# A change to a kernel

A Trainium2 kernel in raw Bass. Each change is traced through the code before it is run; then its result is given, and at the end why.

## The inputs

From the reference program:

~~~python
D_MODEL = 1024
BATCH = 1
SEQ = 256
DEPTH = 1
DEC_BATCH = 8
DEC_SEQ = 16
PAST_LEN = 128
CHUNK = 64
D_RNN = D_MODEL
N_LRU_BLOCKS = 16
LRU_BLOCK = D_RNN // N_LRU_BLOCKS
CONV_WIDTH = 4
LRU_C = 8.0
MLP_CHUNK = 128
N_MLP_GROUPS = 4
MLP_GROUP_DIM = D_MODEL // 8
D_MLP = N_MLP_GROUPS * MLP_GROUP_DIM
SPLITS = (D_RNN, 2 * D_RNN, 2 * D_RNN + D_MLP, 2 * D_RNN + 2 * D_MLP, 2 * D_RNN + 2 * D_MLP + D_MODEL)
N_IN = 2 * D_RNN + 2 * D_MLP + 2 * D_MODEL
N_EXPERTS = 32
TOP_K = 4
D_EXPERT = D_MODEL
SWIGLU_LIMIT = 7.0
SWIGLU_ALPHA = 1.702
MOE_BLOCK = 128
RMS_EPS = 1e-6
LN_EPS = 1e-5
kernel_name = "hawk_gmlp_moe_streaming_step"
_drawn_inputs = setup_inputs
def setup_inputs(seed: int = 0) -> dict:
    key = jax.random.key(seed)
    ks = iter(jax.random.split(key, 40))
    def nrm(shape, scale):
        return jax.random.normal(next(ks), shape, jnp.float32) * scale
    u_a = jax.random.uniform(next(ks), (DEPTH, D_RNN), jnp.float32, minval=0.9, maxval=0.999)
    return {
        "x_prompt": nrm((BATCH, SEQ, D_MODEL), 1.0),
        "x_sample": nrm((DEC_BATCH, DEC_SEQ, D_MODEL), 1.0),
        "state_conv": nrm((DEPTH, DEC_BATCH, CONV_WIDTH - 1, D_RNN), 1.0),
        "state_h": nrm((DEPTH, DEC_BATCH, D_RNN), 0.5),
        "norm1_g": 1.0 + nrm((DEPTH, D_MODEL), 0.02),
        "w_in": nrm((DEPTH, D_MODEL, N_IN), D_MODEL ** -0.5),
        "conv_w": nrm((DEPTH, CONV_WIDTH, D_RNN), CONV_WIDTH ** -0.5),
        "conv_b": nrm((DEPTH, D_RNN), 0.01),
        "w_rg": nrm((DEPTH, N_LRU_BLOCKS, LRU_BLOCK, LRU_BLOCK), LRU_BLOCK ** -0.5),
        "b_rg": nrm((DEPTH, D_RNN), 0.01),
        "w_ig": nrm((DEPTH, N_LRU_BLOCKS, LRU_BLOCK, LRU_BLOCK), LRU_BLOCK ** -0.5),
        "b_ig": nrm((DEPTH, D_RNN), 0.01),
        "lru_lambda": jnp.log(u_a) - jnp.log1p(-u_a),
        "ln_v_g": 1.0 + nrm((DEPTH, D_MLP), 0.02),
        "ln_v_b": nrm((DEPTH, D_MLP), 0.01),
        "w_s": nrm((DEPTH, N_MLP_GROUPS, MLP_CHUNK, MLP_CHUNK), MLP_CHUNK ** -0.5),
        "b_s": 1.0 + nrm((DEPTH, N_MLP_GROUPS, MLP_CHUNK), 0.1),
        "w_proj_a": nrm((DEPTH, D_RNN, D_MODEL), D_RNN ** -0.5),
        "w_proj_b": nrm((DEPTH, D_MLP, D_MODEL), D_MLP ** -0.5),
        "w_out": nrm((DEPTH, D_MODEL, D_MODEL), D_MODEL ** -0.5),
        "norm2_g": 1.0 + nrm((DEPTH, D_MODEL), 0.02),
        "w_router": nrm((DEPTH, D_MODEL, N_EXPERTS), D_MODEL ** -0.5),
        "b_router": nrm((DEPTH, N_EXPERTS), 0.01),
        "w_gate_up": nrm((DEPTH, N_EXPERTS, D_MODEL, 2 * D_EXPERT), D_MODEL ** -0.5),
        "b_gate_up": nrm((DEPTH, N_EXPERTS, 2 * D_EXPERT), 0.01),
        "w_down": nrm((DEPTH, N_EXPERTS, D_EXPERT, D_MODEL), D_EXPERT ** -0.5),
        "b_down": nrm((DEPTH, N_EXPERTS, D_MODEL), 0.01),
        "final_norm_g": 1.0 + nrm((D_MODEL,), 0.02),
    }
def setup_inputs(seed=0):
    import zlib
    import numpy as np
    out = dict(_drawn_inputs(seed))
    spreads = {}
    factors = {'b_rg': 23.801,
     'b_ig': 15.854,
     'ln_v_g': 2.831,
     'ln_v_b': 4.607,
     'b_gate_up': 8.0,
     'b_down': 8.0,
     'final_norm_g': 9.685}
    for name, (base, spread) in spreads.items():
        noise = np.random.default_rng([zlib.crc32(name.encode()), seed]).standard_normal(out[name].shape)
        drawn = base * np.exp(spread * noise) if base else spread * noise
        out[name] = __import__('jax').numpy.asarray(drawn.astype(out[name].dtype))
    for name, factor in factors.items():
        out[name] = (out[name] * factor).astype(out[name].dtype)
    return out
~~~

## The kernel

This version passes the check below. Parts that the changes do not touch are left out, as marked.

~~~python
from contextlib import ExitStack
import concourse.bass as bass
from concourse import mybir
ALU = mybir.AluOpType
ACT = mybir.ActivationFunctionType
F32 = mybir.dt.float32
F32R = mybir.dt.float32r
BF16 = mybir.dt.bfloat16
I32 = mybir.dt.int32
U32 = mybir.dt.uint32
AX_X = mybir.AxisListType.X
P = 128
D = 1024
CB = D // P
# ... lines 15 to 17 left out
TT = T // P
# ... lines 19 to 23 left out
NE = 32
# ... lines 25 to 28 left out
UC = 512
MIX_RING = 2
MIX_SPLIT = 3
SLOTS = 64
RING_AT = (65536, 73728, 81920, 90112, 155648, 163840, 49152, 57344, 0, 24576, 8192, 32768, 16384, 40960, 139264, 147456)
RINGS = len(RING_AT)
# ... lines 35 to 50 left out
OVER_STEP = 2 * SLOTS
OVER_SLOTS = tuple((LOADS[LAST] + m_) % RINGS for m_ in range(EXP_U))
OVER_ROWS = 5
OVER_GROUP = 8
OVER_GROUPS = -(-(T * TOPK // (SLOTS + 1)) // OVER_GROUP)
OVER_N = OVER_GROUP * OVER_GROUPS + 1
COMBINE_BANKS = (4, 6, 4)
def strips(shape):
    w = NE if shape is WIDE else SLOTS
    owner = [x for width, x in shape for _ in range(width // w)]
    return [(w * i, w, x) for i, x in enumerate(owner)]
FAR = 1000.0
G1_R, CBIAS_R, BRG_R, BIG_R, LAM_R, CONVW_R = 0, 8, 16, 24, 32, 40
# ... lines 64 to 70 stand in the diff
    w_gate_up, b_gate_up, w_down, b_down, final_norm_g,
    y_prompt, y_sample, new_conv_prompt, new_h_prompt, new_conv_sample, new_h_sample, new_v_sample,
):
    base = (nc.sbuf_base + 31) // 32 * 32
    with ExitStack() as ctx:
        def at(name, offset, shape, dt=F32):
            return nc.alloc_sbuf_tensor_at(name, shape, dt, offset=base + offset)
        def sem(name):
            return ctx.enter_context(nc.semaphore(name))
        split_h = at("split_h", 0, [P, MIX_SPLIT, KB, UC], F32R)
        split_l = at("split_l", 24576, [P, MIX_SPLIT, KB, UC], F32R)
        raw = at("raw", 49152, [P, MIX_RING, KB, UC])
        wexp = [at(f"wexp{i}", offset, [P, 2 * D]) for i, offset in enumerate(RING_AT)]
# ... lines 84 to 95 left out
        xt = at("xt", 102400, [P, CB, P])
        g1 = at("g1", 106496, [P, 2, UC])
        u1 = at("u1", 110592, [P, 2, UC])
# ... lines 99 to 107 left out
        bias_hl = at("bias_hl", 114688, [2 * NE, 2 * D], F32R)
# ... lines 109 to 113 left out
        pos_q = at("pos_q", 180224, [P, TT, NE])
# ... lines 115 to 118 left out
        sel = at("sel", 174592, [2 * NE, P], F32R)
        gtab = at("gtab", 175104, [P, TT, NE, 2])
        gcol = at("gcol", 175872, [P, TT, 2, 2])
        tg = at("tg", 175936, [P, 2])
        gate_now = at("gate_now", 175968, [P, 1])
        pick = at("pick", 186880, [P, TT, P])
# ... lines 125 to 138 left out
        ident = at("ident", 210432, [P, P])
        iota_s = at("iota_s", 209920, [P, P])
        cols = at("cols", 210944, [P, N2_R])
        tri = at("tri", 211232, [P, P], BF16)
# ... lines 143 to 145 left out
        over_f = at("over_f", 100544, [1, OVER_N])
        gat = at("gat", 100736, [P, TT, NE])
        h0 = small[:, 0:64].rearrange("p (c b) -> p c b", b=ST)
        st8 = small[:, 64:128]
# ... lines 150 to 155 stand in the diff
        brb = at("brb", 101984, [P, NE])
        lg = at("lg", 106496, [P, TT, NE])
        lgr = at("lgr", 106880, [P, TT, NE])
        mx = at("mx", 107264, [P, TT, 8])
        ex = at("ex", 107392, [P, TT, NE])
        logits_q = at("logits_q", 107776, [P, T])
        mask = at("mask", 112128, [P, TT, NE], BF16)
        iota_p = at("iota_p", 98432, [P, P])
        gat_t = at("gat_t", 201728, [3 * NE, T], F32R)
        gat3 = at("gat3", 203264, [P, TT, 3, NE])
# ... lines 166 to 175 left out
        xn2 = at("xn2", 126976, [P, TT, D])
        squares = at("squares", 201728, [P, D])
        squares3 = at("squares3", 126976, [P, 2, UC])
# ... lines 179 to 182 left out
        n2c = small[:, 256:264]
        ps = ctx.enter_context(nc.psum_tensor("ps", [P, 8, 512], F32))
        x_loaded, rows_loaded = [sem(f"x_loaded{t}") for t in range(TT)], sem("rows_loaded")
        lruw_loaded, ws_loaded, ln_loaded = sem("lruw_loaded"), sem("ws_loaded"), sem("ln_loaded")
        late_loaded, y_loaded, bias_loaded = sem("late_loaded"), sem("y_loaded"), sem("bias_loaded")
        fnb_loaded = sem("fnb_loaded")
        mix_landed = [sem(f"mix_landed{i}") for i in range(MIX_RING)]
        exp_landed = [sem(f"exp_landed{i}") for i in range(RINGS)]
        high_done, low_done, unit_used = sem("high_done"), sem("low_done"), sem("unit_used")
        const_ready, pool_step, dve_step = sem("const_ready"), sem("pool_step"), sem("dve_step")
        zeroed = sem("zeroed")
        squared, rstd_in, rstd_out, xs_ready = sem("squared"), sem("rstd_in"), sem("rstd_out"), sem("xs_ready")
        rows_turned, rows_copied, xs_turned, xn_high, xn_ready = (
            sem("rows_turned"), sem("rows_copied"), sem("xs_turned"), sem("xn_high"), sem("xn_ready"))
        lam_in, lam_exp, lam_ln_in, lam_ln, lam_ready = (
            sem("lam_in"), sem("lam_exp"), sem("lam_ln_in"), sem("lam_ln"), sem("lam_ready"))
        z_ready, z_evac, conv_done = sem("z_ready"), sem("z_evac"), sem("conv_done")
        gates_mm, gates_read, decay_ready, mult_in, mult_ready, lru_ready, scanned = (
            sem("gates_mm"), sem("gates_read"), sem("decay_ready"), sem("mult_in"), sem("mult_ready"),
            sem("lru_ready"), sem("scanned"))
        vmix_read = sem("vmix_read")
        v_mm, v_read, ln_in, ln_out, v_ready = sem("v_mm"), sem("v_read"), sem("ln_in"), sem("ln_out"), sem("v_ready")
        ws_turned, ws_ready, vmix_mm, yb_ready = sem("ws_turned"), sem("ws_ready"), sem("vmix_mm"), sem("yb_ready")
        pb_mm, pb_read, pa_mm, mrg_ready, wo_mm, y_ready = (
            sem("pb_mm"), sem("pb_read"), sem("pa_mm"), sem("mrg_ready"), sem("wo_mm"), sem("y_ready"))
        st_packed, st_turned, st_ready = sem("st_packed"), sem("st_turned"), sem("st_ready")
        sq2, r2_in, r2_out, xn2_ready, y_turned, yt_ready, wr_loaded, wr_ready = (
            sem("sq2"), sem("r2_in"), sem("r2_out"), sem("xn2_ready"), sem("y_turned"), sem("yt_ready"),
            sem("wr_loaded"), sem("wr_ready"))
        logits_mm, top_ready, top_exp, mask_ready, pos_mm, post_mm, gat3_ready, gtab_ready = (
            sem("logits_mm"), sem("top_ready"), sem("top_exp"), sem("mask_ready"), sem("pos_mm"),
            sem("post_mm"), sem("gat3_ready"), sem("gtab_ready"))
        quarters_mm, quarters_ready = sem("quarters_mm"), sem("quarters_ready")
        gat_ready = sem("gat_ready")
        pick_ready, pick_used, sel_ready, sel_used = (
            sem("pick_ready"), sem("pick_used"), sem("sel_ready"), sem("sel_used"))
        order_ready, table_ready, column_ready, column_seen = (
            sem("order_ready"), sem("table_ready"), sem("column_ready"), sem("column_seen"))
        gathered, xt_ready, tg_ready, pick_tg_ready, out_ready, combined, y_added, gcol_ready = (
            sem("gathered"), sem("xt_ready"), sem("tg_ready"), sem("pick_tg_ready"), sem("out_ready"), sem("combined"),
            sem("y_added"), sem("gcol_ready"))
        wexp_used, gu_mm, clipped, up_clipped, silu_done, act_ready, act_turned, act_t_high, act_t_low = (
            sem("wexp_used"), sem("gu_mm"), sem("clipped"), sem("up_clipped"), sem("silu_done"), sem("act_ready"),
# ... lines 226 to 231 stand in the diff
            sem("sq3"), sem("r3_in"), sem("r3_out"), [sem(f"out_final{t}") for t in range(TT)], sem("stored"))
        def halves(w):
            return w.rearrange("o (h j p) n -> (o h) p j n", j=KB, p=P)
        win, wpa, wpb, wout = halves(w_in), halves(w_proj_a), halves(w_proj_b), halves(w_out)
        wgu = w_gate_up.rearrange("o e (k p) n -> (o e) k p n", p=P)
        wdn = w_down.rearrange("o e (m p k) n -> (o e) m p (k n)", k=2, p=P)
        def mix_unit(n):
            if n < PB_U:
                c = IN_CHUNKS[n // 2]
                return win[n % 2][:, :, c * UC:(c + 1) * UC]
            if n < PA_U:
                c = n - PB_U
                return wpb[0][:, :, c * UC:(c + 1) * UC]
            w, m = (wpa, n - PA_U) if n < WO_U else (wout, n - WO_U)
            return w[m % 2][:, :, m // 2 * UC:(m // 2 + 1) * UC]
# ... lines 247 to 250 left out
        def exp_slot(unit):
            return wexp[unit % RINGS][:]
        def wait_part(eng, ready, parts, k, i, unit):
            if i < parts - 1:
                eng.wait_ge(ready, (parts - 1) * k + i + 1)
            else:
                eng.wait_ge(unit_used, unit + 1)
# ... lines 258 to 260 left out
        def _(sp):
# ... lines 262 to 271 left out
            for n in range(MIX_U):
# ... lines 273 to 275 left out
                if n == PA_U:
                    sp.wait_ge(v_ready, 1)
                    sp.dma_start(new_v_sample.rearrange("o b s d -> (o b s) d"), v[:, 2, :]).then_inc(stored, 16)
# ... lines 279 to 282 left out
            sp.wait_ge(stored, 16)
# ... lines 284 to 297 left out
            sp.dma_start(new_conv_prompt.rearrange("o b k d -> (o b k) d"), state_out[0:3, :]).then_inc(stored, 16)
            sp.dma_start(new_conv_sample.rearrange("o b k d -> (o b k) d"), state_out[3:27, :]).then_inc(stored, 16)
            sp.dma_start(new_h_prompt.rearrange("o b d -> (o b) d"), state_out[27:28, :]).then_inc(stored, 16)
            sp.dma_start(new_h_sample.rearrange("o b d -> (o b) d"), state_out[28:36, :]).then_inc(stored, 16)
# ... lines 302 to 307 left out
            for n in range(RINGS, 2 * EXP_U):
                sp.wait_ge(wexp_used, n - RINGS + 1)
                sp.dma_start(exp_slot(n), exp_unit(n % 2, n // 2)).then_inc(exp_landed[n % RINGS], 16)
            sp.wait_ge(order_ready, 1)
            def load_pass(unit, later, ids, ring):
                for n in range(EXP_U * len(ids)):
                    m, x = n // len(ids), n % len(ids)
                    sp.wait_ge(wexp_used, later + (unit + n - ring(n) + 1))
                    sp.dma_start(exp_slot(unit + n), exp_unit(ids[x], m)).then_inc(exp_landed[(unit + n) % RINGS], 16)
# ... lines 317 to 329 left out
            for t, dst in ((0, y_prompt[:, 0:P, :].rearrange("o p d -> (o p) d")), (1, y_prompt[:, P:2 * P, :].rearrange("o p d -> (o p) d")),
                           (2, y_sample.rearrange("b s d -> (b s) d"))):
                sp.wait_ge(out_final[t], 1)
                sp.dma_start(dst, y[:, t, :]).then_inc(stored, 16)
            sp.wait_ge(stored, 8 * 16)
        @block.gpsimd
        def _(pool):
            step = [0]
            def link(ins):
                step[0] += 1
                ins.then_inc(pool_step, 1)
                pool.wait_ge(pool_step, step[0])
            link(pool.memset(ident[:], 0.0))
            pool.affine_select(out=ident[:], in_=ident[:], compare_op=ALU.not_equal, fill=1.0, base=0,
                               pattern=[[-1, P]], channel_multiplier=1).then_inc(const_ready, 1)
            pool.memset(lruw[:], 0.0).then_inc(zeroed, 1)
            pool.memset(ws_raw[:, 1], 0.0).then_inc(zeroed, 1)
            pool.memset(xpad[:, :, 0:CW - 1], 0.0).then_inc(const_ready, 1)
# ... lines 348 to 356 left out
            pool.dma_start(lng[:], ln_v_g.broadcast_to([P, DM])).then_inc(ln_loaded, 16)
            pool.dma_start(lnb[:], ln_v_b.broadcast_to([P, DM])).then_inc(ln_loaded, 16)
            pool.dma_start(bsb[:], b_s.broadcast_to([P, MG, P])).then_inc(ln_loaded, 16)
            link(pool.memset(tri[:], 1.0))
            link(pool.affine_select(out=tri[:], in_=tri[:], compare_op=ALU.is_gt, fill=0.0, base=0,
                                    pattern=[[1, P]], channel_multiplier=-1))
            link(pool.memset(ones_b[:], 1.0))
            for k in range(2):
                pool.wait_ge(ws_ready, k + 1)
                pool.affine_select(out=wst[:, k], in_=wst[:, k], compare_op=ALU.is_ge, fill=0.0, base=0,
                                   pattern=[[0, MG], [1, P]], channel_multiplier=-1).then_inc(const_ready, 1)
# ... lines 368 to 377 left out
            pool.affine_select(out=onehot[:], in_=onehot[:], compare_op=ALU.not_equal, fill=1.0, base=-3 * NE,
                               pattern=[[-1, NE]], channel_multiplier=1).then_inc(const_ready, 1)
            pool.dma_start(brb[:], b_router.broadcast_to([P, NE])).then_inc(late_loaded, 16)
            pool.wait_ge(gates_mm, 4)
            pool.dma_start(fnb[:], final_norm_g.rearrange("(o d) -> o d", o=1).broadcast_to([P, D])).then_inc(fnb_loaded, 16)
            pool.wait_ge(unit_used, PA_U)
            for k in range(2):
                pool.dma_start(bias_raw[k * NE:(k + 1) * NE, :], b_gate_up.rearrange("o e n -> (o e) n")).then_inc(bias_loaded, 16)
            pool.wait_ge(mrg_ready, CB)
            pool.dma_start(wr[:], w_router.rearrange("o (c p) e -> p (o c) e", p=P)).then_inc(wr_loaded, 16)
# ... lines 388 to 393 stand in the diff
                      allow_small_or_imprecise_dtypes=True).then_inc(const_ready, 1)
            def picks(it, shape):
                pool.wait_ge(column_ready, it)
                pool.sem_inc(column_seen, 1)
                for t in range(TT):
                    s0 = 0
                    for width, x in shape:
                        i_ = pool.tensor_scalar(pick[:, t, s0:s0 + width], iota_p[:, 0:width], pos_e[:, t, x:x + 1], None, ALU.is_equal)
                        s0 += width
                i_.then_inc(pick_ready, 1)
# ... lines 404 to 406 left out
            def two_columns(it, a, b):
                pool.wait_ge(pick_used, it)
                pool.tensor_copy(pos_e[:, :, 0:1], pos_q[:, :, bass.ds(a, 1)])
                pool.tensor_copy(pos_e[:, :, 1:2], pos_q[:, :, bass.ds(b, 1)]).then_inc(column_ready, 1)
            def gates_and_bias(it, a, b, split):
                pool.tensor_copy(gcol[:, :, 0:1, :], gtab[:, :, bass.ds(a, 1), :])
                pool.tensor_copy(gcol[:, :, 1:2, :], gtab[:, :, bass.ds(b, 1), :]).then_inc(gcol_ready, 1)
                pool.wait_ge(sel_used, it)
                pool.tensor_copy(sel[:, 0:split], onehot[0:2 * NE, bass.ds(a, 1)].broadcast_to([2 * NE, split]))
                pool.tensor_copy(sel[:, split:P], onehot[0:2 * NE, bass.ds(b, 1)].broadcast_to([2 * NE, P - split])).then_inc(sel_ready, 1)
            def prepare(it, unit):
                ranks, shape = UNITS[unit]
# ... lines 419 to 421 left out
                else:
                    one_column(it, pos_q, ids[0])
                picks(it, shape)
                gates_and_bias(it, ids[0], ids[-1], min(shape[0][0], 96))
            pool.tensor_copy(sel[:].rearrange("p (x s) -> p x s", x=2), onehot[0:2 * NE, 0:2].unsqueeze(2).broadcast_to([2 * NE, 2, SLOTS])).then_inc(sel_ready, 1)
            pool.wait_ge(gtab_ready, 1)
            pool.tensor_copy(gcol[:], gtab[:, :, 0:2, :]).then_inc(gcol_ready, 1)
# ... lines 429 to 433 left out
            with pool.Fori(0, OVER_GROUPS) as a:
                with pool.If(a < groups_on):
                    for b in range(OVER_GROUP):
# ... lines 437 to 441 left out
                        gates_and_bias(it, e, e, SLOTS)
# ... lines 443 to 445 left out
        def _(act):
            def high(n):
# ... lines 448 to 450 left out
                act.activation(split_h[:, n % MIX_SPLIT], raw[:, n % MIX_RING], ACT.Copy).then_inc(high_done, 1)
# ... lines 452 to 459 left out
            for c in range(CB):
                act.wait_ge(xs_turned, c + 1)
                act.activation(act_h[:, c, :], ps[:, c, 0:T], ACT.Identity, scale=cols[:, G1_R + c:G1_R + c + 1]).then_inc(xn_high, 1)
# ... lines 463 to 480 left out
            def sigmoids(hf):
                for k, (dst, r) in enumerate(((lru_r, BRG_R), (lru_i, BIG_R))):
                    act.wait_ge(gates_mm, 2 * hf + k + 1)
                    for b in range(4):
                        bank = 4 * (1 - k) + b
# ... lines 486 to 488 left out
                        i_ = act.activation(dst[:, b], ps[:, bank, 0:T], ACT.Sigmoid, bias=cols[:, col:col + 1])
                    i_.then_inc(gates_read, 1)
            def decays(hf):
                act.wait_ge(lam_ready, 1)
                act.wait_ge(gates_read, 2 * hf + 1)
                for b in range(4):
                    act.activation(lru_a[:, b], lru_r[:, b], ACT.Exp, scale=st8[:, 48 + 4 * hf + b:49 + 4 * hf + b])
                for b in range(4):
                    i_ = act.activation(lru_r[:, b], lru_r[:, b], ACT.Tanh, scale=st8[:, 56 + 4 * hf + b:57 + 4 * hf + b])
# ... lines 498 to 519 left out
            act.preload_act_table(ACT.Sqrt)
            def square(k, t):
# ... lines 522 to 525 left out
                act.activation(squares[:, UC * (n % 2):UC * (n % 2) + UC], y[:, t, UC * k:UC * k + UC], ACT.Square,
                               accum_out=rt[:, 48 + n:49 + n]).then_inc(sq2, 1)
            def evacuate_turned(k, t):
                act.wait_ge(y_turned, TT * k + t + 1)
                act.activation(yt[:, 4 * k:4 * k + 4, t * P:(t + 1) * P],
                               ps[:, 4 + t, :].rearrange("p (c t) -> p c t", t=P), ACT.Copy).then_inc(yt_ready, 1)
            def normalise(t):
                act.activation(xn2[:, t, :], y[:, t, :], ACT.Copy, scale=rt[:, 8 + t:9 + t]).then_inc(xn2_ready, 1)
# ... lines 534 to 542 left out
            evacuate_turned(1, 1)
            act.wait_ge(quarters_mm, 1)
            act.activation(logits_q[:], ps[:, 3, 0:T], ACT.Copy).then_inc(quarters_ready, 1)
            act.wait_ge(unit_used, MIX_U)
# ... lines 547 to 555 stand in the diff
            act.wait_ge(top_ready, TT)
# ... lines 557 to 563 stand in the diff
                    for c in range(4):
                        i_ = act.activation(xt[:, 4 * k + c, :], ps[:, 4 + k, c * P:(c + 1) * P], ACT.Copy, scale=n2c[:, 4 * k + c:4 * k + c + 1])
                    i_.then_inc(xt_ready, 1)
            def experts_pass(it, used, loads, last):
                for j in range(2):
                    act.wait_ge(clipped, it * 2 + (j + 1))
                    act.activation(g1[:, j], g1[:, j], ACT.Silu, scale=ALPHA).then_inc(silu_done, 1)
                if last:
                    act.preload_act_table(ACT.Sqrt)
                else:
                    evacuate_tokens(it + 1, (0,))
                act.wait_ge(act_turned, it * 2 + 1)
                act.activation(act_t[:, 0:4, :].rearrange("p c s -> p (c s)"), ps[:, 0, :], ACT.Copy).then_inc(act_t_high, 1)
                if not last:
                    evacuate_tokens(it + 1, (1,))
                act.wait_ge(gate_ready, it + 1)
                if last:
                    for c in range(2):
                        act.wait_ge(last_mm, c + 1)
                        act.activation(out_h[:, UC * c:UC * c + UC], ps[:, 6 + c, :], ACT.Copy, scale=gate_now[:, 0:1]).then_inc(last_high, 1)
                    return
# ... lines 585 to 591 stand in the diff
            groups_on = act.value_load(cnt_i[0:1, 0:1], min_val=0, max_val=OVER_GROUPS)
            with act.Fori(0, OVER_GROUPS) as a:
                with act.If(a < groups_on):
                    for b in range(OVER_GROUP):
# ... lines 596 to 598 left out
            for n in range(2 * TT):
# ... lines 600 to 603 left out
                act.activation(squares3[:, n % 2], y[:, t, UC * c:UC * c + UC], ACT.Square, accum_out=rt[:, 32 + n:33 + n]).then_inc(sq3, 1)
# ... lines 605 to 608 left out
        def _(dve):
            step = [0]
            def link(ins):
                step[0] += 1
                ins.then_inc(dve_step, 1)
                dve.wait_ge(dve_step, step[0])
# ... lines 615 to 619 left out
            link(dve.tensor_scalar(st8[:, 4:4 + TT], st8[:, 0:TT], 1.0 / D, RMS_EPS, ALU.mult, ALU.add))
# ... lines 621 to 626 left out
            dve.tensor_copy(n2c, ps[:, 0, N2_R:ROWS])
# ... lines 628 to 649 left out
            dve.tensor_scalar(one, st8[:, 24:32], 1.0, None, ALU.add).then_inc(lam_ln_in, 1)
# ... lines 651 to 672 left out
            def lru(hf):
                cs = slice(4 * hf, 4 * hf + 4)
# ... lines 675 to 692 left out
                dve.tensor_copy(pack[:, cs, 28:36], xc[:, cs, SEQ:T].rearrange("p c (b s) -> p c b s", s=SF)[:, :, :, SF - 1]).then_inc(st_packed, 1)
                link(dve.tensor_tensor(ga[:, cs], xc[:, cs], ga[:, cs], ALU.mult))
            def lru_split(hf):
                cs = slice(4 * hf, 4 * hf + 4)
                dve.wait_ge(unit_used, PB_U)
                link(dve.tensor_copy(act_h[:, cs], ga[:, cs]))
                dve.tensor_tensor(act_l[:, cs], ga[:, cs], act_h[:, cs].bitcast(F32), ALU.subtract).then_inc(lru_ready, 1)
# ... lines 700 to 717 left out
            dve.tensor_tensor(v[:], v[:], lnb[:].unsqueeze(1).broadcast_to([P, TT, DM]), ALU.add).then_inc(v_ready, 1)
# ... lines 719 to 729 left out
            for c in range(NZ):
# ... lines 731 to 738 left out
                if c == 2:
                    dve.wait_ge(z_evac, 4 + 8)
                    dve.wait_ge(const_ready, 2)
# ... lines 742 to 760 left out
            for k in range(2):
                for b in range(4):
# ... lines 763 to 767 left out
                    link(dve.tensor_tensor(gate_a[:, c, :], gate_a[:, c, :], gate_b[:, c, :], ALU.add))
# ... lines 769 to 773 left out
            link(dve.tensor_copy(bias_hl[:], bias_raw[:]))
            dve.tensor_tensor(bias_hl[NE:2 * NE, :], bias_raw[NE:2 * NE, :], bias_hl[NE:2 * NE, :].bitcast(F32), ALU.subtract)
            def add_mix(k, t):
                wait_part(dve, wo_mm, TT, k, t, WO_U + 2 * k + 1)
                dve.tensor_tensor(y[:, t, UC * k:UC * k + UC], y[:, t, UC * k:UC * k + UC], ps[:, 4 * (1 - k) + t, :],
                                  ALU.add).then_inc(y_ready, 1)
            def mean_square(ts, squared_parts, done):
                n, m = ts.start, ts.stop
                dve.wait_ge(sq2, squared_parts)
                link(dve.tensor_tensor(rt[:, n:m], rt[:, 48 + n:48 + m], rt[:, 48 + TT + n:48 + TT + m], ALU.add))
                link(dve.tensor_scalar(rt[:, 4 + n:4 + m], rt[:, n:m], 1.0 / D, RMS_EPS, ALU.mult, ALU.add))
                dve.reciprocal(rt[:, 4 + n:4 + m], rt[:, 4 + n:4 + m]).then_inc(r2_in, 1)
            def top_four(t):
                dve.wait_ge(r2_out, 1 if t < 2 else 2)
                dve.wait_ge(logits_mm, t + 1)
                link(dve.scalar_tensor_tensor(out=lg[:, t], in0=ps[:, LOGIT_BANKS[t], 0:NE], scalar=rt[:, 8 + t:9 + t], in1=brb[:],
                                              op0=ALU.mult, op1=ALU.add))
# ... lines 791 to 793 left out
                dve.tensor_tensor(mask[:, t], lg[:, t], lgr[:, t], ALU.not_equal).then_inc(mask_ready, 1)
# ... lines 795 to 803 left out
            dve.tensor_tensor(wr[:], wr[:], n2c.unsqueeze(2).broadcast_to([P, CB, NE]), ALU.mult).then_inc(wr_ready, 1)
            dve.wait_ge(late_loaded, 4 * 16)
            link(dve.tensor_copy(bdn_hl[:], bdn[:]))
            link(dve.tensor_tensor(bdn_hl[NE:2 * NE, :], bdn[NE:2 * NE, :], bdn_hl[NE:2 * NE, :].bitcast(F32), ALU.subtract))
            add_mix(1, 0)
            add_mix(1, 1)
            mean_square(slice(0, 2), TT + 2, 1)
# ... lines 811 to 833 stand in the diff
            link(dve.tensor_tensor(ex[:], ex[:], mask[:], ALU.mult))
            link(dve.tensor_reduce(rt[:, 20:20 + TT], ex[:], AX_X, ALU.add))
            link(dve.reciprocal(rt[:, 24:24 + TT], rt[:, 20:20 + TT]))
            link(dve.tensor_tensor(gat[:], ex[:], rt[:, 24:24 + TT].unsqueeze(2).broadcast_to([P, TT, NE]), ALU.mult))
            dve.tensor_scalar(gtab[:, :, :, 0], gat[:], 1.0 / ALPHA, None, ALU.mult).then_inc(gtab_ready, 1)
            dve.tensor_copy(gat3[:], gat[:].unsqueeze(2).broadcast_to([P, TT, 3, NE])).then_inc(gat3_ready, 1)
            def token_gates(it, split, first=False):
                dve.wait_ge(pick_used, it + 1)
# ... lines 842 to 850 stand in the diff
            dve.wait_ge(post_mm, 1)
            link(dve.tensor_copy(gat_t[:], ps[0:3 * NE, 6, 0:T]))
            dve.tensor_tensor(gat_t[2 * NE:3 * NE, :], ps[2 * NE:3 * NE, 6, 0:T], gat_t[2 * NE:3 * NE, :].bitcast(F32),
                              ALU.subtract).then_inc(gat_ready, 1)
            link(dve.scalar_tensor_tensor(out=key[:], in0=iota_s[:, 0:NE], scalar=-1.0 / 64, in1=cnt[:], op0=ALU.mult, op1=ALU.add))
# ... lines 856 to 858 left out
            link(dve.tensor_tensor(larger[:], key[:].unsqueeze(1).broadcast_to([P, NE, NE]),
                                   key[:].unsqueeze(2).broadcast_to([P, NE, NE]), ALU.is_gt))
            link(dve.tensor_reduce(rank[:], larger[:], AX_X, ALU.add))
            link(dve.tensor_tensor(ranked[:], rank[0:1].unsqueeze(1).broadcast_to([1, NE, NE]),
                                   iota_s[0:1, 0:NE].unsqueeze(2).broadcast_to([1, NE, NE]), ALU.is_equal))
            link(dve.tensor_tensor(ranked[:], ranked[:], iota_s[0:1, 0:NE].unsqueeze(1).broadcast_to([1, NE, NE]), ALU.mult))
            link(dve.tensor_reduce(order_f[:], ranked[:], AX_X, ALU.add))
            dve.tensor_copy(order_i[:], order_f[:]).then_inc(order_ready, 1)
            def over_counts():
                link(dve.memset(cap[:, 0], float(SLOTS)))
                for r, more in ((WIDE_RANK, 32), (SOLO_RANKS[0], 64), (SOLO_RANKS[1], 64), (NARROW_RANK, -32)):
                    link(dve.tensor_scalar(cap[:, 1], rank[:], float(r), float(more), ALU.is_equal, ALU.mult))
                    link(dve.tensor_tensor(cap[:, 0], cap[:, 0], cap[:, 1], ALU.add))
                for j in range(1, 3):
                    i_ = dve.tensor_scalar(cap[:, j], cap[:, 0], float(OVER_STEP * j), None, ALU.add)
                link(i_)
                for j in range(3):
                    i_ = dve.tensor_tensor(pos_o[:, :, 1 + j * NE:1 + (j + 1) * NE], pos_q[:],
                                           cap[:, j].unsqueeze(1).broadcast_to([P, TT, NE]), ALU.subtract)
                dve.memset(pos_o[:, :, 0:1], -FAR)
                dve.memset(over_v[:], 1.0)
                link(dve.tensor_tensor(found[:], cnt[0:1].unsqueeze(1).broadcast_to([1, 3, NE]), cap[0:1], ALU.is_gt))
                flat_found = found[:].rearrange("p j e -> p (j e)")
                link(dve.tensor_tensor_scan(over_v[:], over_v[:], flat_found, 0.0, ALU.mult, ALU.add))
                link(dve.scalar_tensor_tensor(out=groups[:], in0=iota_s[0:1, 0:OVER_GROUPS], scalar=float(OVER_GROUP),
                                              in1=over_v[0:1, 3 * NE - 1:3 * NE].broadcast_to([1, OVER_GROUPS]),
                                              op0=ALU.mult, op1=ALU.is_lt))
                link(dve.tensor_reduce(group_n[:], groups[:], AX_X, ALU.add))
                dve.tensor_copy(cnt_i[:], group_n[:])
                link(dve.tensor_tensor(flat_found, flat_found, over_v[:], ALU.mult))
            def over_tables(row):
                    flat_found = found[:].rearrange("p j e -> p (j e)")
                    for dst, idx in ((over_q, iota_s[0:1, 1:3 * NE + 1].unsqueeze(1).broadcast_to([1, OVER_ROWS, 3 * NE])),
                                     (over_e, iota_s[0:1, 0:NE].unsqueeze(1).broadcast_to([1, OVER_ROWS * 3, NE]))):
                        link(dve.tensor_tensor(over_eq[:], flat_found.unsqueeze(1).broadcast_to([1, OVER_ROWS, 3 * NE]),
                                               iota_s[0:1, row + 1:row + OVER_ROWS + 1].unsqueeze(2).broadcast_to([1, OVER_ROWS, 3 * NE]), ALU.is_equal))
                        flat = over_eq[:] if dst is over_q else over_eq[:].rearrange("p n (j e) -> p (n j) e", e=NE)
                        link(dve.tensor_tensor(flat, flat, idx, ALU.mult))
                        link(dve.tensor_reduce(over_f[0:1, row:row + OVER_ROWS], over_eq[:], AX_X, ALU.add))
# ... lines 898 to 902 left out
            def add_to_tokens(it, t):
                dve.wait_ge(combined, it * TT + (t + 1))
                b = COMBINE_BANKS[t]
                dve.tensor_tensor(y[:, t, :], y[:, t, :], ps[:, b:b + 2, :].rearrange("p a b -> p (a b)"), ALU.add).then_inc(y_added, 1)
            def experts_pass(it, used, loads, split, table_row=None):
# ... lines 908 to 911 left out
                for j in range(2):
# ... lines 913 to 920 left out
                    dve.scalar_tensor_tensor(out=u1[:, j], in0=u1[:, j], scalar=1.0, in1=g1[:, j],
                                             op0=ALU.add, op1=ALU.mult).then_inc(act_ready, 1)
                dve.wait_ge(act_turned, it * 2 + 2)
                dve.tensor_copy(act_t[:, 4:8, :].rearrange("p c s -> p (c s)"), ps[:, 1, :]).then_inc(act_t_low, 1)
                dve.wait_ge(tg_ready, it + 1)
                dve.tensor_scalar(pick_tg[:], iota_t[:], tg[:, 1:2], None, ALU.is_equal).then_inc(pick_tg_ready, 1)
                dve.tensor_copy(gate_now[:], tg[:, 0:1]).then_inc(gate_ready, 1)
                if not split:
                    dve.wait_ge(gate_ready, it + 1)
                    for c in range(2):
                        dve.wait_ge(last_high, c + 1)
                        dve.scalar_tensor_tensor(out=out_l[:, UC * c:UC * c + UC], in0=ps[:, 6 + c, :], scalar=gate_now[:, 0:1],
                                                 in1=out_h[:, UC * c:UC * c + UC].bitcast(F32), op0=ALU.mult, op1=ALU.subtract).then_inc(last_low, 1)
# ... lines 934 to 953 left out
            for n in range(2 * TT):
                c, t = n // TT, n % TT
                dve.wait_ge(last_combined, n + 1)
                dve.tensor_tensor(y[:, t, UC * c:UC * c + UC], y[:, t, UC * c:UC * c + UC], ps[:, 2 * t + c, :], ALU.add).then_inc(last_added, 1)
# ... lines 958 to 969 left out
        def _(pe):
# ... lines 971 to 974 left out
            pe.wait_ge(const_ready, 1)
# ... lines 976 to 1047 left out
            pe.wait_ge(const_ready, 4)
# ... lines 1049 to 1083 left out
            def turn_tokens(k, t):
# ... lines 1085 to 1087 left out
                for c in range(4):
                    i_ = pe.transpose(ps[:, 4 + t, c * P:(c + 1) * P], y[:, t, UC * k + c * P:UC * k + (c + 1) * P], ident[:])
# ... lines 1090 to 1098 left out
            for c in range(CB):
                i_ = pe.transpose(ps[0:36, 4 * (c // 4) + 3, (c % 4) * P:(c % 4 + 1) * P], pack[:, c, :], ident[:])
# ... lines 1101 to 1119 left out
            pe.wait_ge(quarters_ready, 1)
            pe.wait_ge(const_ready, 5)
            for t in range(TT):
                i_ = pe.matmul(ps[:, LOGIT_BANKS[t], 0:NE], logits_q[:, t * P:(t + 1) * P], onehot[:], start=True, stop=t < 2)
# ... lines 1124 to 1144 stand in the diff
                    for t in range(TT):
                        i_ = pe.matmul(ps[:, 4 + c // 4, c % 4 * P:(c % 4 + 1) * P], xn2[:, t, c * P:(c + 1) * P],
# ... lines 1147 to 1156 stand in the diff
                for k in range(2):
                    o = ps[:, COMBINE_BANKS[t] + k, :]
                    pe.matmul(o, pick_tg[:, t * P:(t + 1) * P], out_h[:, UC * k:UC * k + UC], start=True, stop=False)
                    i_ = pe.matmul(o, pick_tg[:, t * P:(t + 1) * P], out_l[:, UC * k:UC * k + UC], start=False, stop=True)
                i_.then_inc(combined, 1)
            def down_bias(t):
                for k in range(2):
                    i_ = pe.matmul(ps[:, COMBINE_BANKS[t] + k, :], gat_t[:, t * P:(t + 1) * P], bdn_hl[:, UC * k:UC * k + UC], start=True, stop=True)
                i_.then_inc(combined, 1)
            def add_up(it, first, tiles):
                if first:
# ... lines 1168 to 1172 left out
                for t in tiles:
                    if t == 2:
                        pe.wait_ge(y_added, it * TT + 1)
                    if first:
# ... lines 1177 to 1179 left out
            def turn(it, j):
                pe.wait_ge(act_ready, it * 2 + (j + 1))
                for c in range(4):
                    rows_ = u1[:, j, 2 * P * (c // 2):2 * P * (c // 2 + 1)].rearrange("p (q k) -> p k q", k=2)[:, c % 2, :]
                    i_ = pe.transpose(ps[:, j, c * P:(c + 1) * P], rows_, ident[:])
                i_.then_inc(act_turned, 1)
            def experts_pass(it, unit, later, experts, shape, first, last):
# ... lines 1187 to 1208 stand in the diff
                        add_up(it, first, (2,))
                if not last:
                    pe.wait_ge(y_added, it * TT + TT)
                    gather(it + 1)
                turn(it, 0)
                turn(it, 1)
                if not last:
                    token_gates(it + 1)
                pe.wait_ge(act_t_high, it + 1)
                pe.wait_ge(act_t_low, it + 1)
                for m in range(CB // 2):
                    for x in range(experts):
                        landed(experts * (CB + m) + x)
# ... lines 1222 to 1224 left out
                    for kk, c in steps:
                        k = 2 * m + kk
                        for s0, w, x in strips(shape):
                            i_ = pe.matmul(ps[s0:s0 + w, 6 + c, :], act_t[:, k, s0:s0 + w],
                                           wexp[(unit + experts * (CB + m) + x) % RINGS][:, D * kk + UC * c:D * kk + UC * c + UC],
                                           start=k == 0, stop=k == CB - 1)
                        if last and k == CB - 1:
# ... lines 1232 to 1243 stand in the diff
            groups_on = pe.value_load(cnt_i[0:1, 0:1], min_val=0, max_val=OVER_GROUPS)
            with pe.Fori(0, OVER_GROUPS) as a:
                with pe.If(a < groups_on):
                    for b in range(OVER_GROUP):
# ... lines 1248 to 1253 left out
            for c in range(2):
                pe.wait_ge(last_low, c + 1)
                for t in range(TT):
                    o = ps[:, 2 * t + c, :]
                    pe.matmul(o, pick_tg[:, t * P:(t + 1) * P], out_h[:, UC * c:UC * c + UC], start=True, stop=False)
                    pe.matmul(o, pick_tg[:, t * P:(t + 1) * P], out_l[:, UC * c:UC * c + UC], start=False, stop=True).then_inc(last_combined, 1)
# ... lines 1260 to 1281 left out
~~~

## The check

Each version is built for the chip and then run in the instruction-level simulator with its race detector on. The run must end, and the outputs must be finite and agree with the reference within bounds. A version can fail by a data race, a semaphore race, a deadlock, NaN or inf, wrong values, a read of memory that it has not written, or a refusal by the build. The simulator fills memory that was never written with NaN and refuses most reads of bytes that still belong to an earlier tile.

## Change 1, to the kernel above

~~~diff
--- before.py
+++ after.py
@@ -64,7 +64,7 @@
 N2_R = CONVW_R + CW * CB
 ROWS = N2_R + CB
 LOGIT_BANKS = (4, 5, 7)
-POS_BANKS, COUNT_BANK = (4, 5, 1), 0
+POS_BANKS, COUNT_BANK = (4, 1, 0), 5
 def hawk_gmlp_moe_streaming_step(
     nc, x_prompt, x_sample, state_conv, state_h, norm1_g, w_in, conv_w, conv_b, w_rg, b_rg, w_ig, b_ig,
     lru_lambda, ln_v_g, ln_v_b, w_s, b_s, w_proj_a, w_proj_b, w_out, norm2_g, w_router, b_router,
@@ -150,6 +150,7 @@
         pack = at("pack", 100352, [P, CB, 36])
         ones_b = at("ones_b", 101504, [P, P], BF16)
         onehot = at("onehot", 101760, [P, NE])
+        zero_b = at("zero_b", 98944, [P, UC], BF16)
         cnt_i = at("cnt_i", 101888, [1, 1], I32)
         slot_p = at("slot_p", 101920, [P, 1])
         pos_e = at("pos_e", 102112, [P, TT, 2])
@@ -226,6 +227,7 @@
             sem("act_turned"), sem("act_t_high"), sem("act_t_low"))
         out_high, gate_ready = sem("out_high"), sem("gate_ready")
         r3_mean = sem("r3_mean")
+        pick_early, xt_first, gates_first = sem("pick_early"), sem("xt_first"), sem("gates_first")
         last_mm, last_high, last_low, last_combined, last_added = (
             sem("last_mm"), sem("last_high"), sem("last_low"), sem("last_combined"), sem("last_added"))
         sq3, r3_in, r3_out, out_final, stored = (
@@ -388,6 +390,7 @@
             for k in range(3):
                 pool.dma_start(bdn[k * NE:(k + 1) * NE, :], b_down.rearrange("o e n -> (o e) n")).then_inc(late_loaded, 16)
             pool.wait_ge(const_ready, 5)
+            link(pool.memset(zero_b[:], 0.0))
             link(pool.iota(iota_p[:], pattern=[[1, P]], base=int(FAR), channel_multiplier=0, allow_small_or_imprecise_dtypes=True))
             link(pool.iota(iota_t[:], pattern=[[1, T]], base=0, channel_multiplier=0, allow_small_or_imprecise_dtypes=True))
             pool.iota(gtab[:, :, :, 1], pattern=[[P, TT], [0, NE]], base=0, channel_multiplier=1,
@@ -547,9 +550,9 @@
             act.wait_ge(r2_out, 1)
             normalise(0)
             square(1, 2)
+            normalise(1)
             act.wait_ge(r2_in, 2)
             act.activation(rt[:, 10:11], rt[:, 6:7], ACT.Sqrt).then_inc(r2_out, 1)
-            normalise(1)
             act.wait_ge(r2_out, 2)
             normalise(2)
             act.preload_act_table(ACT.Exp)
@@ -557,7 +560,6 @@
             for t in range(TT):
                 i_ = act.activation(ex[:, t], lg[:, t], ACT.Exp, bias=rt[:, 16 + t:17 + t])
             i_.then_inc(top_exp, 1)
-            act.preload_act_table(ACT.Silu)
             def evacuate_tokens(it, halves_):
                 for k in halves_:
                     act.wait_ge(gathered, it * 2 + (k + 1))
@@ -585,7 +587,11 @@
                 act.wait_ge(wexp_used, used + EXP_U * loads)
                 act.activation(out_h[:], ps[:, 6:8, :].rearrange("p a b -> p (a b)"), ACT.Copy, scale=gate_now[:, 0:1]).then_inc(out_high, 1)
             act.wait_ge(stored, 5 * 16)
-            evacuate_tokens(0, (0, 1))
+            act.wait_ge(gathered, 2)
+            for c in range(4, CB):
+                i_ = act.activation(xt[:, c, :], ps[:, 3, (c - 4) * P:(c - 3) * P], ACT.Copy, scale=n2c[:, c:c + 1])
+            i_.then_inc(xt_ready, 2)
+            act.preload_act_table(ACT.Silu)
             for it in range(LAST):
                 experts_pass(it, LOADS[it], len(UNITS[it][0]), False)
             act.wait_ge(table_ready, 1)
@@ -811,23 +817,28 @@
             top_four(0)
             top_four(1)
             add_mix(1, 2)
+            def positions(t):
+                dve.wait_ge(pos_mm, t + 1)
+                dve.wait_ge(mask_ready, t + 1)
+                link(dve.scalar_tensor_tensor(out=pos_q[:, t], in0=mask[:, t], scalar=FAR, in1=ps[:, POS_BANKS[t], P:P + NE],
+                                              op0=ALU.mult, op1=ALU.add))
+                return dve.tensor_tensor(pick[:, t].rearrange("p (x s) -> p x s", x=2), iota_p[:, 0:SLOTS].unsqueeze(1).broadcast_to([P, 2, SLOTS]),
+                                         pos_q[:, t, 0:2].unsqueeze(2).broadcast_to([P, 2, SLOTS]), ALU.is_equal)
+            dve.wait_ge(const_ready, 6)
+            positions(0).then_inc(pick_early, 1)
+            positions(1).then_inc(pick_early, 1)
             for half in range(2):
                 dve.wait_ge(y_turned, 2 * TT)
                 dve.tensor_copy(yt[:, 4 + 2 * half:6 + 2 * half, 2 * P:3 * P],
                                 ps[:, 6, 256 * half:256 * half + 256].rearrange("p (c t) -> p c t", t=P)).then_inc(yt_ready, 1)
             mean_square(slice(2, 3), 2 * TT, 2)
             top_four(2)
-            dve.wait_ge(const_ready, 6)
-            for t in range(TT):
-                dve.wait_ge(pos_mm, t + 1)
-                dve.wait_ge(mask_ready, t + 1)
-                i_ = dve.scalar_tensor_tensor(out=pos_q[:, t], in0=mask[:, t], scalar=FAR, in1=ps[:, POS_BANKS[t], P:P + NE],
-                                              op0=ALU.mult, op1=ALU.add)
-            link(i_)
-            for t in range(TT):
-                i_ = dve.tensor_tensor(pick[:, t].rearrange("p (x s) -> p x s", x=2), iota_p[:, 0:SLOTS].unsqueeze(1).broadcast_to([P, 2, SLOTS]),
-                                       pos_q[:, t, 0:2].unsqueeze(2).broadcast_to([P, 2, SLOTS]), ALU.is_equal)
-            i_.then_inc(pick_ready, 1)
+            positions(2).then_inc(pick_ready, 1)
+            dve.wait_ge(stored, 5 * 16)
+            dve.wait_ge(gathered, 1)
+            for c in range(4):
+                i_ = dve.tensor_scalar(xt[:, c, :], ps[:, 2, c * P:(c + 1) * P], n2c[:, c:c + 1], None, ALU.mult)
+            i_.then_inc(xt_first, 1)
             dve.wait_ge(pos_mm, TT + 1)
             dve.tensor_copy(cnt[:], ps[:, COUNT_BANK, P:P + NE])
             dve.wait_ge(top_exp, 1)
@@ -842,9 +853,10 @@
                 if not first:
                     dve.wait_ge(pick_tg_ready, it)
                     dve.wait_ge(gate_ready, it)
-                dve.tensor_copy(tg[:, 1:2], ps[:, 2, 1:2])
-                dve.tensor_copy(tg[0:split, 0:1], ps[0:split, 2, 0:1])
-                dve.tensor_copy(tg[split:P, 0:1], ps[split:P, 2, 2:3]).then_inc(tg_ready, 1)
+                b = 7 if first else 2
+                dve.tensor_copy(tg[:, 1:2], ps[:, b, 1:2])
+                dve.tensor_copy(tg[0:split, 0:1], ps[0:split, b, 0:1])
+                dve.tensor_copy(tg[split:P, 0:1], ps[split:P, b, 2:3]).then_inc(tg_ready, 1)
             def split_of(unit):
                 return 96 if UNITS[unit][1] is WIDE else SLOTS
             token_gates(0, SLOTS, True)
@@ -1124,21 +1136,43 @@
                 if t < 2:
                     i_.then_inc(logits_mm, 1)
             mix_tokens(1, 1, 2, range(2, 4))
+            def count_before(s_):
+                pe.wait_ge(mask_ready, s_ + 1)
+                for t in range(s_, TT):
+                    i_ = pe.matmul(ps[:, POS_BANKS[t], P:P + NE], tri[:] if s_ == t else ones_b[:], mask[:, s_, :], start=s_ == 0, stop=s_ == t)
+                    if t == s_:
+                        i_.then_inc(pos_mm, 1)
+            def first_tokens(t, cs):
+                pe.wait_ge(xn2_ready, t + 1)
+                if t < 2:
+                    pe.wait_ge(pick_early, t + 1)
+                else:
+                    pe.wait_ge(pick_ready, 1)
+                for c in cs:
+                    i_ = pe.matmul(ps[:, 2 + c // 4, c % 4 * P:(c % 4 + 1) * P], xn2[:, t, c * P:(c + 1) * P], pick[:, t],
+                                   start=False, stop=t == TT - 1 and c % 4 == 3)
+                    if t == TT - 1 and c % 4 == 3:
+                        i_.then_inc(gathered, 1)
+            count_before(0)
+            count_before(1)
             turn_tokens(1, 2)
+            pe.wait_ge(const_ready, 6)
+            for b in (2, 3):
+                pe.matmul(ps[:, b, :], ones_b[:], zero_b[:], start=True, stop=False)
+            first_tokens(0, range(0, 3))
             for c in range(4):
                 if c % 2 == 0:
                     pe.wait_ge(yt_ready, TT + 3 + c // 2)
                 i_ = pe.matmul(ps[:, LOGIT_BANKS[2], 0:NE], yt[:, 4 + c, 2 * P:3 * P], wr[:, 4 + c, :], start=False, stop=c == 3)
             i_.then_inc(logits_mm, 1)
-            for s_ in range(TT):
-                pe.wait_ge(mask_ready, s_ + 1)
-                for t in range(s_, TT):
-                    i_ = pe.matmul(ps[:, POS_BANKS[t], P:P + NE], tri[:] if s_ == t else ones_b[:], mask[:, s_, :], start=s_ == 0, stop=s_ == t)
-                    if t == s_:
-                        i_.then_inc(pos_mm, 1)
-                i_ = pe.matmul(ps[:, COUNT_BANK, P:P + NE], ones_b[:], mask[:, s_, :], start=s_ == 0, stop=s_ == TT - 1)
+            first_tokens(0, range(3, 8))
+            first_tokens(1, range(0, 1))
+            count_before(2)
+            first_tokens(1, range(1, 8))
+            first_tokens(2, range(0, 8))
+            for t in range(TT):
+                i_ = pe.matmul(ps[:, COUNT_BANK, P:P + NE], ones_b[:], mask[:, t, :], start=t == 0, stop=t == TT - 1)
             i_.then_inc(pos_mm, 1)
-            pe.wait_ge(xn2_ready, TT)
             def gather(it):
                 pe.wait_ge(pick_ready, it + 1)
                 for c in range(CB):
@@ -1147,10 +1181,10 @@
                                        pick[:, t], start=t == 0, stop=t == TT - 1)
                     if c % 4 == 3:
                         i_.then_inc(gathered, 1)
-            def token_gates(it):
+            def token_gates(it, bank=2):
                 pe.wait_ge(gcol_ready, it + 1)
                 for t in range(TT):
-                    i_ = pe.matmul(ps[:, 2, 0:4], pick[:, t], gcol[:, t].rearrange("p x k -> p (x k)"),
+                    i_ = pe.matmul(ps[:, bank, 0:4], pick[:, t], gcol[:, t].rearrange("p x k -> p (x k)"),
                                    start=t == 0, stop=t == TT - 1)
                 i_.then_inc(pick_used, 1)
             def combine(it, t):
@@ -1187,22 +1221,36 @@
                 def landed(n):
                     slot, turn_ = (unit + n) % RINGS, (unit + n) // RINGS + 1
                     pe.wait_ge(exp_landed[slot], later * 16 + 16 * turn_ if later is not None and slot in OVER_SLOTS else 16 * turn_)
-                pe.wait_ge(tg_ready, it + 1)
-                pe.wait_ge(sel_ready, it + 1)
-                for b in range(4):
-                    i_ = pe.matmul(ps[:, b, :], sel[:], bias_hl[:, UC * b:UC * b + UC], start=True, stop=False)
-                i_.then_inc(sel_used, 1)
-                pe.wait_ge(xt_ready, it * 2 + 2)
+                if first:
+                    pe.wait_ge(xt_first, 1)
+                else:
+                    pe.wait_ge(tg_ready, it + 1)
+                    pe.wait_ge(xt_ready, it * 2 + 2)
                 for k in range(CB):
                     for x in range(experts):
                         landed(experts * k + x)
+                    if first and k == 4:
+                        pe.wait_ge(xt_ready, 2)
                     for b in (0, 2, 1, 3):
+                        if first and k == 0 and b == 3:
+                            pe.wait_ge(xt_ready, 2)
                         for s0, w, x in strips(shape):
                             i_ = pe.matmul(ps[s0:s0 + w, b, :], xt[:, k, s0:s0 + w],
-                                           wexp[(unit + experts * k + x) % RINGS][:, UC * b:UC * b + UC], start=False, stop=k == CB - 1)
+                                           wexp[(unit + experts * k + x) % RINGS][:, UC * b:UC * b + UC], start=k == 0, stop=k == CB - 1)
                         if k == CB - 1 and b == 2:
                             i_.then_inc(gu_mm, 1)
                     i_.then_inc(wexp_used, experts)
+                    if k == 0:
+                        pe.wait_ge(sel_ready, it + 1)
+                        for b in range(4):
+                            i_ = pe.matmul(ps[:, b, :], sel[:], bias_hl[:, UC * b:UC * b + UC], start=False, stop=False)
+                        i_.then_inc(sel_used, 1)
+                        if first:
+                            token_gates(0, 7)
+                            pe.wait_ge(gat3_ready, 1)
+                            for t in range(TT):
+                                i_ = pe.transpose(ps[0:3 * NE, 6, t * P:(t + 1) * P], gat3[:, t].rearrange("p k e -> p (k e)"), ident[:])
+                            i_.then_inc(post_mm, 1)
                     if k == 1:
                         add_up(it, first, (0, 1))
                     if k == 3:
@@ -1232,12 +1280,6 @@
                             i_.then_inc(last_mm, 1)
                     if not last or m < CB // 2 - 1:
                         i_.then_inc(wexp_used, experts)
-            gather(0)
-            token_gates(0)
-            pe.wait_ge(gat3_ready, 1)
-            for t in range(TT):
-                i_ = pe.transpose(ps[0:3 * NE, 6, t * P:(t + 1) * P], gat3[:, t].rearrange("p k e -> p (k e)"), ident[:])
-            i_.then_inc(post_mm, 1)
             for it in range(LAST):
                 experts_pass(it, LOADS[it], None, len(UNITS[it][0]), UNITS[it][1], it == 0, False)
             pe.wait_ge(table_ready, 1)
~~~

### Trace

1. The hunks, in order.
- Banks: `POS_BANKS` goes from (4, 5, 1) to (4, 1, 0), and `COUNT_BANK` from 0 to 5.
- `zero_b`: 512 bf16, bytes 98944 to 99968.
- Semaphores: `pick_early`, `xt_first` and `gates_first`; nothing uses the last.
- Pool: one linked memset of `zero_b`.
- ACT: `normalise(1)` moves before the wait on `r2_in` 2. The Silu preload moves later. The first xt evacuation shrinks to c=4..7, from bank 3, with `xt_ready` += 2.
- DVE: `positions(t)` is split, t=0 and 1 run early, and DVE evacuates xt c=0..3 from bank 2. First gates come from bank 7.
- PE: `count_before`, the zero matmuls and `first_tokens` replace `gather(0)`. The first weight matmul takes `start=k == 0`, bias follows k=0, and first gates and gat3 transposes move inside the pass.

2. Space. `iota_p` ends at 98432+512 = 98944, where `zero_b` begins; `zero_b` ends 384 bytes below `pack` (100352). Ring slot 90112 ends at 98304. Some declarations are left out, so a hidden neighbour cannot be excluded. Reads of `zero_b` follow PE's `const_ready` 6, which the last Pool iota raises after `link(pool.memset(zero_b[:], 0.0))`. The bytes are initialised.

3. Positions on PE. `count_before(0)` waits for `mask_ready` 1, then writes columns 128..159 of bank 4 (start, stop), bank 1 (start) and bank 0 (start). Do other readers still hold those banks? Bank 4 held logits 0, read before mask 0. Banks 0 and 1 held mix results, read by `add_mix(1, 0)` and `add_mix(1, 1)`, both ahead of `top_four(0)` on DVE, with linked waits between. `count_before(1)` adds to bank 1 with stop, then bank 0. `count_before(2)` adds to bank 0 with stop. Nothing else starts a group in bank 0 or 1 between these, so the Trainium skill's rule that `first_mm` clears bits over the whole bank (PSUM page) harms no open sum. Logits 2 stay open in bank 7, which no new matmul touches before `logits_mm` 3.

4. Does DVE read a bank that PE is writing? `positions(0)` reads bank 4 after `pos_mm` 1; PE's next targets are 1 and 0. `positions(1)` reads bank 1 after `pos_mm` 2; PE moves to bank 0, then 6, 2 and 3. `positions(2)` reads bank 0 after `pos_mm` 3; PE is then in 2 and 3. No pair shares a bank.

5. Zero matmuls. Bank 2 was last read by `add_mix(1, 2)`. The part of `turn_tokens` that waits is left out, but it transposes the y which that add produces. Bank 3 was read into `logits_q`, closed by `pe.wait_ge(quarters_ready, 1)`. Both zero matmuls cover 128 partitions and 512 columns with start, so data is 0 and every bit is set. `first_tokens` then uses start=False everywhere: t=0, 1, 2 over c=0..7 in any order adds correctly. Coverage: t=0 takes 0..2 then 3..7, t=1 takes 0 then 1..7, t=2 takes 0..7. Each pair occurs once. Only columns c=3 and 7 carry stop; `last_mm` has no effect on hardware by the PSUM page.

6. Early writes of `pos_q` (180224) and `pick` (186880). Previously they followed `logits_mm` 3; now they precede the last reads of `yt`. Is `yt` on those bytes? Its declaration is left out, so this stays open. `const_ready` 6 covers `iota_p`, and each `pos_q` write is linked before `pick` reads it. PE reads `pick` after `pick_early` t+1 or `pick_ready` 1.

7. Cycles among engines. PE needs masks 0 and 1; DVE makes them from `logits_mm` 1 and 2, issued earlier. `turn_tokens(1, 2)` needs `add_mix(1, 2)`, which precedes DVE's position waits. `first_tokens(0, …)` needs `xn2_ready` 1, from ACT after `unit_used`, and the first pick. ACT then squares tile 2 and normalises 1, whose `rt[:, 9]` comes from the first square root (`r2_out` 1). PE supplies logits 2 after DVE's two yt copies; DVE makes mask 2; `pos_mm` 3 releases `positions(2)`; `pick_ready` 1 releases t=2. No wait points backward.

8. xt. State stores guard both writers: DVE and ACT each wait for `stored` 5*16. DVE waits for `gathered` 1 and reads bank 2 while PE fills bank 3; ACT waits for 2. PE then writes counts in bank 5, whose logits 1 are already read. Operands are legal: one PSUM tensor and a [P,1] pointer scalar, fp32 out to SBUF. `xt_ready` gets 2, so pass 1 waits for 4 after two more increments. Pass 1's ACT write to xt c=0..3 follows `gathered` 3, after PE's `xt_first` wait and pass-0 reads.

9. The first expert pass, k=0, b order 0, 2, 1, 3. Bank 0: positions 2 read. Bank 2: `xt_first`. Bank 1: positions 1 read. Bank 3: guarded by `pe.wait_ge(xt_ready, 2)` before b=3, and xt c=4..7 again at k=4. Start on strips: 64 wide clears quadrants 0-1 then 2-3; 32 wide clears one quadrant each. None clears its neighbour. The bias matmul then adds over all partitions with bits set; k=1..7 add; k=7 stops.

10. `tg_ready` is no longer awaited in pass 0. Who protects bank 7? After k=0, `token_gates(0, 7)` writes 7[0:4]; logits 2 were read before `pick_ready` 1. The next writer is `down_bias(1)` at k=1, banks 6 and 7. It reads `gat_t`, which DVE finishes (`gat_ready`) after `token_gates(0, SLOTS, True)` has read bank 7 and after reading bank 6. The wait on `gat_ready` is presumably in the left-out head of `add_up`; it cannot be quoted. Bank 5's count is read earlier on DVE than `gat_ready`. Passes from 1 on still wait for `tg_ready` it+1 before bank 2.

11. Could moving gates into the pass lock up? DVE reaches its `pick_used` 1 wait after raising `xt_first`, `gtab_ready` and `gat3_ready`. ACT gave `top_exp` before its `gathered` wait. Pool raises `sel_ready` 1 first and `gcol_ready` 1 after `gtab_ready`. PE gets all of them, raises `pick_used` and `post_mm`, and DVE goes on. Pool rewrites `pick` only after `pick_used` 1, which follows all first reads. `sel_used` follows the bias reads.

12. Activation tables: Copy needs no special function, and Silu is preloaded before `experts_pass`. Exp runs earlier under its own preload.

13. Weighing. No printed line gives a fault. The riskiest new access is bank 7 for the first gates, closed by DVE order up to `gat_ready` and the `gat_t` dependence of `down_bias`. Remaining doubt lies in hidden addresses: `zero_b`'s neighbours, and the early `pos_q` and `pick` against `yt`, which would show as a race. The forecast is a pass.

Verdict before the run: it passes the check (chance of passing: 77 in 100).

### Result

The version passed the check. It also gave the right result on a Trainium2 chip.

## Why change 1 passed

A near version failed with a data race:

~~~text
PsumBankConflict: PSUM bank conflict (core 0): PE WRITE(ps) and the earlier DVE READ(ps) both use PSUM bank 5, partitions 0-31, and nothing orders them: the earlier instruction is DVE instruction #247 and engine PE is only synchronized with DVE instructions through #245.
[cut]
~~~

From that version to this one:

~~~diff
--- before.py
+++ after.py
@@ -65,5 +65,5 @@
 ROWS = N2_R + CB
 LOGIT_BANKS = (4, 5, 7)
-POS_BANKS, COUNT_BANK = (4, 5, 1), 0
+POS_BANKS, COUNT_BANK = (4, 1, 0), 5
 def hawk_gmlp_moe_streaming_step(
     nc, x_prompt, x_sample, state_conv, state_h, norm1_g, w_in, conv_w, conv_b, w_rg, b_rg, w_ig, b_ig,
@@ -1143,5 +1143,4 @@
                     if t == s_:
                         i_.then_inc(pos_mm, 1)
-                return pe.matmul(ps[:, COUNT_BANK, P:P + NE], ones_b[:], mask[:, s_, :], start=s_ == 0, stop=s_ == TT - 1)
             def first_tokens(t, cs):
                 pe.wait_ge(xn2_ready, t + 1)
@@ -1152,5 +1151,5 @@
                 for c in cs:
                     i_ = pe.matmul(ps[:, 2 + c // 4, c % 4 * P:(c % 4 + 1) * P], xn2[:, t, c * P:(c + 1) * P], pick[:, t],
-                                   start=False, stop=t == TT - 1)
+                                   start=False, stop=t == TT - 1 and c % 4 == 3)
                     if t == TT - 1 and c % 4 == 3:
                         i_.then_inc(gathered, 1)
@@ -1169,7 +1168,10 @@
             first_tokens(0, range(3, 8))
             first_tokens(1, range(0, 1))
-            count_before(2).then_inc(pos_mm, 1)
+            count_before(2)
             first_tokens(1, range(1, 8))
             first_tokens(2, range(0, 8))
+            for t in range(TT):
+                i_ = pe.matmul(ps[:, COUNT_BANK, P:P + NE], ones_b[:], mask[:, t, :], start=t == 0, stop=t == TT - 1)
+            i_.then_inc(pos_mm, 1)
             def gather(it):
                 pe.wait_ge(pick_ready, it + 1)
~~~

The change brings the position matmuls forward. `count_before(0)` now starts on `mask_ready` 1, while DVE may still be in `top_four(1)`, which reads logits 1 from bank 5 (`LOGIT_BANKS` is (4, 5, 7)). The line that keeps this right is `POS_BANKS, COUNT_BANK = (4, 1, 0), 5`. The early writes go to bank 4, read before mask 0, and to banks 1 and 0, whose `add_mix` reads precede `top_four(0)`. Bank 5 is first rewritten by the count matmuls, after `mask_ready` 3 and `pick_ready` 1, both later on DVE than that read.

The near version had (4, 5, 1), so `count_before(0)` wrote bank 5. Its message shows a PE write and the earlier DVE read #247 in bank 5, with PE synchronized only through #245. Likely #245 is the mask write of `top_four(0)` and #247 the logits read of `top_four(1)`; the message does not name them. The kernel before the change also used bank 5, but there the position matmuls came after the `yt_ready` waits, whose last DVE copies follow `top_four(1)`.

The rule is in the PSUM page of the Trainium skill: two engines on one bank and quadrant must be ordered, whatever the columns. The changed `stop` flag has no effect on hardware by the same page.

The trace in hindsight. The forecast was right. Steps 3 and 8 decide the case: step 3 clears banks 4, 1 and 0 as targets after mask 0, and step 8 has the counts in bank 5, "whose logits 1 are already read". The trace does not say that the bank swap is what makes the early start safe, nor does it quote the wait that orders bank 5; `mask_ready` 2 in `count_before(1)` already does, since DVE raises it after the logits 1 read, and `mask_ready` 3 in `count_before(2)` comes later still.

Steps 2, 5, 6 and 10 leaned on left-out lines. The pass settles for the checker the neighbours of `zero_b`, the early `pos_q` and `pick` writes against `yt`, the wait in `turn_tokens`, and the `gat_ready` guard of `down_bias`. The chip run gave the right result as well.

To carry over. When matmuls are moved ahead to an earlier semaphore value, list for each PSUM bank they write the last read by another engine, at any columns, and check that the awaited increment comes after that read.
